# A change to a kernel

A Trainium2 kernel in Tile. Each change is traced through the code before it is run; then its result is given, and at the end why.

## The inputs

From the reference program:

~~~python
D_MODEL = 1024
BATCH = 1
SEQ = 256
DEPTH = 1
D_MIX = D_MODEL
D_ATT = D_MIX // 2
ATT_HEAD_DIM = 64
ATT_HEADS = D_ATT // ATT_HEAD_DIM
D_MLSTM = D_MIX - D_ATT
MLSTM_HEADS = 4
MLSTM_HEAD_DIM = D_MLSTM // MLSTM_HEADS
IN_WIDTH = 3 * D_ATT + 4 * D_MLSTM + 2 * MLSTM_HEADS
MOBA_BLOCK = 256
MOBA_TOPK = 3
MOBA_Q_CHUNK = 32
ROPE_THETA = 10000.0
MLSTM_CHUNK = 128
CONV_WIDTH = 4
N_GROUPS = 4
EXPERTS_PER_GROUP = 8
N_EXPERTS = N_GROUPS * EXPERTS_PER_GROUP
TOP_K_EXPERTS = 2
D_EXPERT = 512
MOE_BLOCK_ROWS = 256
NORM_EPS = 1e-6
NEG_INF = -1e30
DEPTH_2 = 2
N_MIXERS = 2
GRID_W = 64
Q_BLOCK = 128
EPS = 1e-6
A_HEAD_DIM = 64
A_N_HEADS = D_MODEL // (2 * A_HEAD_DIM)
A_ROT = A_HEAD_DIM // 4
ROPE_THETA_1D = 500000.0
B_HEAD_DIM = 128
B_N_HEADS = D_MODEL // B_HEAD_DIM
B_N_KV = max(1, B_N_HEADS // 4)
B_GROUP = B_N_HEADS // B_N_KV
ROPE_THETA_AXIAL = 10000.0
D_FF = -(-8 * D_MODEL // (3 * 256)) * 256
N_A_LAYERS = (DEPTH_2 + 1) // 2
N_B_LAYERS = DEPTH_2 // 2
def setup_inputs(seed=0):
    out = dict(first_inputs(seed))
    for name, value in second_inputs(seed + 1).items():
        if name != "x":
            out[name + "_2"] = value
    return out
def setup_inputs(seed=0):
    import zlib
    import numpy as np
    out = dict(_drawn_inputs(seed))
    spreads = {}
    factors = {'norm1_g': 8.0,
     'conv_b': 8.0,
     'attn_out_g': 8.0,
     'mlstm_out_g': 8.0,
     'norm2_g': 5.324,
     'b_rg': 8.0,
     'b_re': 8.0,
     'norm_f_g': 2.743,
     'ada_b_2': 3.591,
     'norm1_g_2': 8.0,
     'norm2_g_2': 7.206,
     'a_lam_k1_2': 4.352,
     'a_lam_q2_2': 64.0,
     'a_lam_k2_2': 200.0,
     'a_subln_g_2': 8.0,
     'b_qnorm_g_2': 8.0,
     'b_knorm_g_2': 8.0,
     'final_g_2': 7.179}
    for name, (base, spread) in spreads.items():
        noise = np.random.default_rng([zlib.crc32(name.encode()), seed]).standard_normal(out[name].shape)
        drawn = base * np.exp(spread * noise) if base else spread * noise
        out[name] = jnp.asarray(drawn.astype(out[name].dtype))
    for name, factor in factors.items():
        out[name] = (out[name] * factor).astype(out[name].dtype)
    return out
~~~

## The kernel

This version passes the check below. Parts that the changes do not touch are left out, as marked.

~~~python
import math
from contextlib import ExitStack
import numpy as np
import concourse.bass as bass
import concourse.tile as tile
from concourse import mybir
from concourse._compat import with_exitstack
F32 = mybir.dt.float32
F32R = mybir.dt.float32r
BF = mybir.dt.bfloat16
I32 = mybir.dt.int32
U32 = mybir.dt.uint32
AF = mybir.ActivationFunctionType
OP = mybir.AluOpType
AX = mybir.AxisListType
T, D = 256, 1024
TT, DC = T // 128, D // 128
EPS = 1e-6
NEG = -1e30
NE, CAP, FE = 32, 32, 512
FF = 2816
UNIT = 4096
RING = 4
AHEAD = 1
RING2, RINGC = 4, 1
OVERFLOW_AT = 4
FIN = ((0, 6), (6, 11))
FOUT = ((0, 3), (3, 6))
C_ID, C_IOTA, C_IOTAE, C_N = 0, 128, 160, 192
A_ONEH, A_FREQ, A_N = 0, 512, 544
X_CA, X_SA, X_CX, X_SX, X_N = 0, 16, 32, 160, 288
B_ID, B_TRI, B_MASK, B_MASKT, B_ONE, B_N = 0, 128, 256, 384, 512, 640
# ... lines 33 to 67 left out
    def cols(w):
        n = w.shape[1] // 512
        return cc(w.reshape(DC, 128, n, 512).transpose(2, 1, 0, 3)).reshape(n, 128, UNIT)
    def rows(w):
        k = w.shape[0] // 128
        w = w.reshape(k, 128, D).transpose(1, 0, 2)
        return cc(w).reshape(128, k * D)
    quads = ((0, 1), (3, 4), (2, 5))
    def ada(w):
        w = w.reshape(DC, 128, 6, 2, 512)
        q = np.stack([w[:, :, list(v)] for v in quads])
        q = q.reshape(3, 4, 2, 128, 4, 512).transpose(0, 1, 3, 2, 4, 5)
        return cc(q).reshape(3, 4, 128, UNIT)
    def pc(v):
        return v.reshape(-1, 128).T
    def mcol(b, n1, n2):
        b = b.reshape(6, D)
        return np.concatenate([pc(b[0]), pc(b[1]), pc(n1), pc(b[3]), pc(b[4]), pc(n2)], 1)
# ... lines 86 to 110 left out
    def up(w):
        w = w.reshape(8, 4, 4, 2, 128, FE).transpose(0, 2, 4, 3, 1, 5)
        return cc(w).reshape(8, 4, 128, UNIT)
# ... lines 114 to 133 left out
def block_pair_kernel(ctx: ExitStack, tc: tile.TileContext, d, out, stop=None):
# ... lines 135 to 137 left out
    def mk(pool, shape, dt, tag, **kw):
        cnt[0] += 1
        return pool.tile(shape, dt, tag=tag, name=f"{tag}_{cnt[0]}", **kw)
    def new_pool(name, side="left"):
        st = ExitStack()
        return st.enter_context(tc.tile_pool(name=name, bufs=1, side=side, reuse_waits="tile")), st
    heap = {}
    def tk_(k, shape, dt):
        pool, n = heap[k]
        return mk(pool, shape, dt, f"k{k}", bufs=n)
    def t1(shape, dt=F32):
        return tk_(1, shape, dt)
    def t2(shape, dt=F32):
        return tk_(2, shape, dt)
    def t4(shape, dt=F32):
        return tk_(4, shape, dt)
    base = ctx.enter_context(tc.tile_pool(name="base", bufs=1))
    sm = ctx.enter_context(tc.tile_pool(name="sm", bufs=26))
    ring = ctx.enter_context(tc.tile_pool(name="ring", bufs=RING, side="right"))
    pp = ctx.enter_context(tc.tile_pool(name="ps", bufs=4, space=bass.MemoryType.PSUM))
    def psum():
        return mk(pp, [128, 512], F32, "b")
    def psum_g():
        return mk(pp, [128, 512], F32, "g")
    def small(n, dt=F32):
        assert n <= 32
        return mk(sm, [128, 32], dt, "s")[:, :n]
    units = []
    def plan(name, aps):
        units.extend((name, ap) for ap in aps)
    def ada_units(l, q):
        return [(f"ada{l}.{q}", d["ada"][l, q, u]) for u in range(4)]
    def plan_ada(l, q):
        units.extend(ada_units(l, q))
    def plan_rows(name, ap, k):
        plan(name, [ap[:, n * UNIT:min(k * D, (n + 1) * UNIT)] for n in range((k + 3) // 4)])
    def plan_ffn(l):
        for f in range(2):
            plan(f"fin{l}", [d["fin"][l, n] for n in range(*FIN[f])])
            plan(f"fout{l}", [d["fout"][l, :, n * UNIT:min(22 * D, (n + 1) * UNIT)] for n in range(*FOUT[f])])
# ... lines 178 to 206 left out
    slots = {"pools": [(ring, RING)], "since": 0, "until": second}
    def set_slots(pools, until):
        slots.update(pools=pools, since=len(loaded), until=until)
    def prefetch(n):
        while len(loaded) < min(n, len(units)):
# ... lines 212 to 214 left out
            if i < slots["until"]:
                k = (i - slots["since"]) % sum(n for _, n in slots["pools"])
                for pool, nb in slots["pools"][::-1]:
                    if k < nb:
                        break
                    k -= nb
            w = mk(pool, [128, UNIT], F32, "w", bufs=nb)
            sy.dma_start(w[:, :ap.shape[-1]], ap)
            loaded.append((name, w))
    def take(name):
        prefetch(pos[0] + sum(n for _, n in slots["pools"]))
        got, w = loaded[pos[0]]
        assert got == name, (got, name)
        loaded[pos[0]] = None
        pos[0] += 1
        return w
    def bcast(src, offset, n):
        return bass.AP(tensor=src.tensor, offset=src.offset + offset, ap=[[0, 128], [1, n]])
# ... lines 233 to 264 left out
    RS = -1.0 / 8192
    def rsqrt1(v):
        h = small(1, I32)
        ve.tensor_scalar(h, v.bitcast(I32), 1, None, op0=OP.logical_shift_right)
        y = small(1)
        ve.tensor_scalar(y.bitcast(I32), h, -1.0, float(0x5F3759DF), op0=OP.mult, op1=OP.add)
        for three in (3.0, 12.0, 768.0):
            a = small(1)
            ve.tensor_scalar(a, y, y, v, op0=OP.mult, op1=OP.mult)
            y2 = small(1)
            ve.scalar_tensor_tensor(y2, a, -three, y, op0=OP.add, op1=OP.mult)
            y = y2
        return y
    def mean_eps(ss, n, width):
        v = small(n)
        ve.tensor_scalar(v, ss, 1.0 / width, EPS, op0=OP.mult, op1=OP.add)
        return v
    def emit(steps):
        for _ in steps:
            pass
    def weave(*flows):
        live = [[0, n, steps] for steps, n in flows]
        while live:
            f = min(live, key=lambda f: (f[0] + 0.5) / f[1])
            f[0] += 1
            if next(f[2], live) is live:
                live.remove(f)
    def attention(n, ready, score, value, norm, turn, turn_ready=lambda: True):
        held, late = [], []
        def values():
            p, i, e = held.pop(0)
            value(p, i, e)
            if i == n - 1:
                late.append((p, norm(p)))
        for p in range(4):
            while not ready(p):
                yield
            for i in range(n):
                held.append((p, i, score(p, i)))
                if len(held) > AHEAD:
                    values()
                if late and i >= n // 2 and turn_ready():
                    turn(*late.pop(0))
                yield
# ... lines 309 to 315 left out
    def ada(l, q, ps):
        for u in range(4):
            w = take(f"ada{l}.{q}").rearrange("p (a j n) -> p a j n", a=2, j=4)
            for a in range(2):
                k = 2 * u + a
                for j in range(4):
                    te.matmul(ps[32 * j:32 * j + 32, :], scb[min(l, 1)][:, k, :], w[:, a, j, :],
                              start=k == 0, stop=k == DC - 1)
            yield
    def shift_scale(l, q, col, ps):
        yield from ada(l, q, ps)
        m = t2([128, 512])
        se.copy(m, ps)
        p2 = psum().rearrange("p (c n) -> p c n", c=4)
        for c in range(4):
            te.transpose(p2[:, c, :], m[:, c * 128:(c + 1) * 128], ident)
        ve.tensor_add(col.rearrange("p (j c) -> p j c", j=4), p2[:, :, 0:128:32].rearrange("p c j -> p j c"),
                      mcol[:, l, q, 0:16].rearrange("p (j c) -> p j c", j=4))
        ve.scalar_tensor_tensor(col[:, 8:16], col[:, 8:16], 1.0, mcol[:, l, q, 16:24], op0=OP.add, op1=OP.mult)
    def new_col(q):
        return mk(base, [128, 16], F32, f"col{q}")
    def gates(l, m, ps):
        po.memset(m, 0.0)
        po.dma_start(m[0:128:32, :], d["brow"][l])
        yield from ada(l, 2, ps)
        ve.tensor_add(m, ps, m)
    def spread(m, *gs):
        for j in range(4):
            po.partition_broadcast(gs[j // 2][:, j % 2 * 512:(j % 2 + 1) * 512], m[32 * j:32 * j + 1, :])
    parts = [None, 5]
    def split(w):
        wh = mk(parts[0], [128, 512], F32R, "wh", bufs=parts[1])
        wl = mk(parts[0], [128, 512], F32R, "wl", bufs=parts[1])
        se.copy(wh, w)
        ve.tensor_sub(wl, w, wh.bitcast(F32))
        return wh, wl
    def mm3(ps, ah, al, bh, bl, first, last):
        te.matmul(ps, ah, bh, start=first, stop=False, skip_group_check=True)
        te.matmul(ps, ah, bl, start=False, stop=False, skip_group_check=True)
        te.matmul(ps, al, bh, start=False, stop=last, skip_group_check=True)
    def halves(tag="", pool=None):
        return tuple([mk(pool or parts[0], [128, T], F32R, f"{tag}{n}{k}") for k in range(DC)] for n in ("hi", "lo"))
    def dense(w, hi, lo, evict):
        pss = [psum_g() for _ in range(TT)]
        for k in range(DC):
            wh, wl = split(w[:, k * 512:(k + 1) * 512])
            for t in range(TT):
                s = slice(t * 128, (t + 1) * 128)
                mm3(pss[t], hi[k][:, s], lo[k][:, s], wh, wl, k == 0, k == DC - 1)
            yield
        for t in range(TT):
            evict(t, pss[t])
    def dense_t(w, hi, lo, evict, bank):
        pss = [bank(), bank()]
        for k in range(DC):
            wh, wl = split(w[:, k * 512:(k + 1) * 512])
            for c in range(4):
                o = pss[c // 2][:, (c % 2) * T:(c % 2 + 1) * T]
                cs_ = slice(c * 128, (c + 1) * 128)
                mm3(o, wh[:, cs_], wl[:, cs_], hi[k], lo[k], k == 0 and c % 2 == 0, k == DC - 1 and c % 2 == 1)
            yield
        for i in range(2):
            evict(i, pss[i])
    def rows_into(w, ks, hi, lo, acc, first, last, lead=0, late=None):
        flush = late is None
        late = [] if flush else late
        def piece(t, n, i, c, wh, wl):
            s = slice(t * 128, (t + 1) * 128)
            mm3(acc[t][c], hi[i][:, s], lo[i][:, s], wh, wl, i == first, i == last)
        for n, i in enumerate(ks):
            for c in range(2):
                z = (n, i, c, *split(w[:, n * D + c * 512:n * D + (c + 1) * 512]))
                piece(0, *z)
                late.append(z)
                if len(late) > lead:
                    piece(1, *late.pop(0))
                yield
            flush = flush or i == last
        while flush and late:
            piece(1, *late.pop(0))
    def transpose_pairs(src, ks, evict):
        for k0 in range(0, len(ks), 2):
            ps = psum().rearrange("p (a n) -> p a n", a=2)
            for a in range(2):
                k = ks[k0 + a]
                for t in range(TT):
                    te.transpose(ps[:, a, t * 128:(t + 1) * 128], src[t][:, k * 128:(k + 1) * 128], ident)
            for a in range(2):
                evict(ks[k0 + a], ps[:, a, :])
    def modulate_into(hi, lo, col):
        def f(k, ps):
            a, b = col[:, 8 + k:9 + k], col[:, k:k + 1]
            se.activation(hi[k], ps, AF.Identity, bias=b, scale=a)
            full = t1([128, T])
            ve.tensor_scalar(full, ps, a, b, op0=OP.mult, op1=OP.add)
            po.tensor_sub(lo[k], full, hi[k].bitcast(F32))
        return f
    def scale_into(hi, lo, gain):
        def f(k, ps):
            a = gain(k)
            if a is None:
                se.copy(hi[k], ps)
                ve.tensor_sub(lo[k], ps, hi[k].bitcast(F32))
            else:
                se.activation(hi[k], ps, AF.Copy, scale=a)
                ve.scalar_tensor_tensor(lo[k], ps, a, hi[k].bitcast(F32), op0=OP.mult, op1=OP.subtract)
        return f
    def turn_into(hi, lo, gain, done, nh, k0=0):
        def f(p, oc):
            ps = psum()[:, :nh * T].rearrange("p (h n) -> p h n", h=nh)
            for t in range(TT):
                for h in range(nh):
                    te.transpose(ps[:, h, t * 128:(t + 1) * 128], oc[:, t, h, :], ident)
            for h in range(nh):
                scale_into(hi, lo, gain)(k0 + nh * p + h, ps[:, h, :])
            done.extend(range(k0 + nh * p, k0 + nh * (p + 1)))
        return f
    def out_proj(name, hi, lo, acc, done):
        late = []
        for u in range(2):
            w = take(name)
            for k in range(4 * u, 4 * u + 4):
                while not k in done:
                    yield
                yield from rows_into(w[:, k % 4 * D:(k % 4 + 1) * D], [k], hi, lo, acc, 0, 7, 3 * (k > 5), late)
    def rms_of(src):
        junk = t2([128, D], BF)
        ss = small(1)
        se.activation(junk, src, AF.Square, accum_out=ss)
        return rsqrt1(mean_eps(ss, 1, D))
    def normed(t, h):
        ve.tensor_scalar(h, x[t], rms_of(x[t]), RS, op0=OP.mult, op1=OP.mult)
        return h
    def add_gated(t, n, ps, g):
        s = slice(n * 512, (n + 1) * 512)
        tmp = t2([128, 512])
        ve.tensor_mul(tmp, ps, g[:, s])
        ve.tensor_add(x[t][:, s], x[t][:, s], tmp)
    def finish_with(t):
        sy.dma_start(out[t * 128:(t + 1) * 128], x[t])
    def head_norm(v, nh, w, dst, pre=None):
        sq = t2([128, 512])[:, :nh * w].rearrange("p (h e) -> p h e", h=nh)
        se.activation(sq, v, AF.Square)
        ss = small(nh)
        ve.reduce_sum(ss, sq, axis=AX.X)
        if pre is not None:
            ve.tensor_mul(ss, ss, pre)
            ve.tensor_mul(ss, ss, pre)
        r = rsqrt(mean_eps(ss, nh, w), nh)
        if pre is not None:
            ve.tensor_mul(r, r, pre)
        ve.tensor_mul(dst, v, r[:, :, None].to_broadcast([128, nh, w]))
    def rope_to(dst, src, cs1, cs2, shape):
        n = math.prod(shape[1:])
        def tmp():
            v = t1([128, 256])[:, :n]
            return v.rearrange("p (a b c) -> p a b c", a=shape[1], b=shape[2]) if len(shape) == 4 else v.rearrange(
                "p (a b) -> p a b", a=shape[1])
# ... lines 474 to 499 left out
    se.dma_start(con_a, d["const_a"])
    gates_w = t2([128, DC * 64])
    se.dma_start(gates_w, d["w_gate"])
    post = mk(paa, [128, TT], I32, "pos")
# ... lines 504 to 515 left out
    MG = 12582912.0
# ... lines 517 to 543 left out
    def store_q(dst, t, p2):
        se.activation(dst[:, :, t * 128:(t + 1) * 128], p2, AF.Copy, scale=0.125)
    def store_k(dst, t, p2):
        s = slice(t * 128, (t + 1) * 128)
        n = dst.shape[1]
        se.copy(dst[0:64, 0:n:2, s], p2[0:64])
        ve.tensor_copy(dst[64:128, 1:n:2, s], p2[64:128])
    def transpose4(r):
        p2 = psum().rearrange("p (a n) -> p a n", a=4)
        for a in range(4):
            te.transpose(p2[:, a, :], r[:, a * 128:(a + 1) * 128], ident)
        return p2
    def ev_qk(dst, store):
        def f(t, ps):
            rt = t2([128, 512])
            r = rt.rearrange("p (h e) -> p h e", h=8)
            v = ps.rearrange("p (h e) -> p h e", h=8)
            cs_ = tuple(z[:, t, None, :].to_broadcast([128, 8, 32]) for z in (cos1, sin1))
            rope_to((r[:, :, 0:32], r[:, :, 32:64]), (v[:, :, 0:32], v[:, :, 32:64]), cs_, cs_, [128, 8, 32])
            store(dst, t, transpose4(rt))
        return f
    fill_col = new_col(1)
    gm = t2([128, 512])
    def modulation():
        yield from gates(0, gm, psum_g())
        yield from shift_scale(0, 1, fill_col, psum_g())
# ... lines 570 to 575 left out
    for k in range(DC):
        s = slice(k * 64, k * 64 + 36)
        mm3(psg[:36, :T], gh[:, s], gl[:, s], hi[k], lo[k], k == 0, k == DC - 1)
    gz, gr, ge, gy = t2([128, 3 * 128]), t1([128, T]), t1([128, T]), t1([128, 128])
    for z in (gz, gr, ge, gy):
        po.memset(z, 0.0)
    def g4():
        return t1([4, T])
# ... lines 584 to 619 left out
    def load(v, src):
        tc.keep_in_program_order(po.dma_start(v, src))
        return v
# ... lines 623 to 639 left out
    def score(p, t):
# ... lines 641 to 644 left out
        for a in range(2):
            te.matmul(ps[:, a, :nk], qT[:, p, t * 128:(t + 1) * 128], kT[:, 2 * p + a, :nk], start=True, stop=False)
            te.matmul(ps[:, a, nk - 128:nk], idb, maskb, start=False, stop=True)
        ve.reduce_max(nmx[p][:, 2 * t:2 * t + 2], ps[:, :, :nk], axis=AX.X, negate=True)
        pr = mk(paa, [128, 2, T], F32, "pr", bufs=2)
        for a in range(2):
            i = slice(2 * t + a, 2 * t + a + 1)
            se.activation(pr[:, a, :nk], ps[:, a, :nk], AF.Exp, bias=nmx[p][:, i], accum_out=den[p][:, i])
        return pr
    def value(p, t, pr):
# ... lines 655 to 657 left out
        for a in range(2):
            for k in range(t + 1):
                te.transpose(p2[:, a, k, :], pr[:, a, k * 128:(k + 1) * 128], ident)
        pT = mk(paa, [128, 2, 2, 128], F32, "pT", bufs=2)
        se.copy(pT[:, :, :t + 1], p2[:, :, :t + 1])
        for a in range(2):
# ... lines 664 to 667 left out
    def result():
        return mk(paa, [128, TT, 1, 128], F32, "oc", bufs=2)
    def norm(p):
        oc = result()
        rd = small(4)
        ve.reciprocal(rd, den[p])
        head_norm(outs[p], 4, 64, oc.rearrange("p t o (h e) -> p (t o h) e", h=2), rd)
        return oc
    qkm = mk(paa, [128, DC, T], F32, "qkm")
    def conv_work(n):
        def ev(i, ps):
            for a in range(2):
                c = 4 * n + 2 * i + a
                u = ps[:, a * T:(a + 1) * T]
                acc = qkm[:, c, :]
                se.activation(acc, u, AF.Identity, bias=conv[:, c, 4:5], scale=conv[:, c, 3:4])
                for j in range(3):
                    z = 3 - j
                    ve.scalar_tensor_tensor(acc[:, z:], u[:, :T - z], conv[:, c, j:j + 1], acc[:, z:],
                                            op0=OP.mult, op1=OP.add)
            if n == 1 and i == 1:
                se.activation(qkm, qkm, AF.Silu)
        yield from dense_t(take("w_in"), hi, lo, ev, psum_g)
# ... lines 691 to 693 left out
    acc, done = [], []
    stage = {"vx": False}
    def dense_work():
        for n in range(2):
# ... lines 698 to 711 left out
    def mscore(h, t):
# ... lines 713 to 715 left out
        te.matmul(ps[:, 0, 0:n], con_a[:, A_ONEH + h * 128:A_ONEH + (h + 1) * 128], gz[:, z0:z0 + n],
                  start=True, stop=False)
        te.matmul(ps[:, 0, n - 128:n], idb, masktb, start=False, stop=True)
        for b in range(t + 1):
            te.matmul(ps[:, 1, b * 128:(b + 1) * 128], qkm[:, 4 + h, b * 128:(b + 1) * 128],
                      qkm[:, h, t * 128:(t + 1) * 128], start=True, stop=True)
        ex = mk(paa, [128, 2, T], F32, "pr", bufs=2)[:, 0, :]
        for b in range(t + 1):
            c = (0,) if t == 0 else (4, 1)
# ... lines 725 to 728 left out
    def mvalue(h, t, ex):
        if t == 0:
            mouts[h] = psum()[:, 0:260].rearrange("p (t e) -> p t e", t=2)
        for b in range(t + 1):
            te.matmul(mouts[h][:, t, :], ex[:, b * 128:(b + 1) * 128], vx[:, b, h, :], start=b == 0, stop=b == t)
    def mnorm(h):
        oc = result()
        dn, dm, dr = small(2), small(2), small(2)
        se.activation(dn[:, :, None], mouts[h][:, :, 128:129], AF.Abs)
        ve.tensor_max(dm, dn, gcol[:, 2:4, h])
        ve.reciprocal(dr, dm)
        head_norm(mouts[h][:, :, 0:128], 2, 128, oc.rearrange("p t o e -> p (t o) e"), dr)
        return oc
    turn_heads = turn_into(oh, ol, lambda k: og[:, k:k + 1], done, 1, 4)
    def mturn(h, oc):
        ve.tensor_mul(oc[:, :, 0, :], oc[:, :, 0, :], so[0][:, :, h * 128:(h + 1) * 128])
        turn_heads(h, oc)
    def mixers():
        yield from attention(2, lambda p: True, score, value, norm,
                             turn_into(oh, ol, lambda k: og[:, k:k + 1], done, 1))
        while not stage["vx"]:
            yield
        yield from attention(2, lambda h: True, mscore, mvalue, mnorm, mturn, lambda: len(so) > 0)
    weave((mixers(), 22), (dense_work(), 52))
    heap[2] = (pa, 2)
    attn_a.close()
    ring2, ring2_close = new_pool("ring2", "right")
    set_slots([(ring, RING), (ring2, RING2)], second)
    prefetch(pos[0] + RING + RING2)
    for t in range(TT):
        for c in range(2):
            add_gated(t, c, acc[t][c], g1)
    phase_a.close()
    if stop == "a":
        ring2_close.close()
        for t in range(TT):
            finish_with(t)
        return
    col = fill_col
    pb, phase_b = new_pool("pb")
    heap.update({1: (pb, 2), 2: (pb, 3), 4: (pb, 1)})
    wr = mk(pb, [128, DC, 36], F32, "wr")
    br = mk(pb, [128, 36], F32, "br")
    po.dma_start(wr, d["w_r"].rearrange("p (c k) -> p c k", k=36))
    po.dma_start(br, bcast(d["b_r"], 0, 36))
    shift = t4([128, DC, 128])
    ve.tensor_copy(shift, col[:, 0:DC, None].to_broadcast([128, DC, 128]))
    ps = psum()
    for k in range(DC):
        te.matmul(ps[:, 0:36], shift[:, k, :], wr[:, k, :], start=k == 0, stop=k == DC - 1)
    ve.tensor_add(br, br, ps[:, 0:36])
    hT = mk(pb, [128, TT, DC, 128], F32, "xg", bufs=2)
    lgs, rs = [], []
    for t in range(TT):
        for c in range(2):
            ps = psum().rearrange("p (a n) -> p a n", a=4)
            for a in range(4):
                k = 4 * c + a
                te.transpose(ps[:, a, :], x[t][:, k * 128:(k + 1) * 128], ident)
                if a % 2:
                    se.activation(hT[:, t, k, :], ps[:, a, :], AF.Copy, scale=col[:, 8 + k:9 + k])
                else:
                    ve.tensor_scalar(hT[:, t, k, :], ps[:, a, :], col[:, 8 + k:9 + k], None, op0=OP.mult)
        r = small(1)
        ve.tensor_scalar(r, rms_of(x[t]), RS, None, op0=OP.mult)
        rs.append(r)
        ps = psum()
        for k in range(DC):
            te.matmul(ps[:, 0:36], hT[:, t, k, :], wr[:, k, :], start=k == 0, stop=k == DC - 1)
        lg = mk(pb, [128, 40], F32, f"lg{t}")
        po.memset(lg[:, 4:8], -3.0e38)
        ve.scalar_tensor_tensor(lg[:, 0:4], ps[:, 0:4], r, br[:, 0:4], op0=OP.mult, op1=OP.add)
        ve.scalar_tensor_tensor(lg[:, 8:40], ps[:, 4:36], r, br[:, 4:36], op0=OP.mult, op1=OP.add)
        lgs.append(lg)
    Mb, W = [], []
    for t in range(TT):
        g8, gi = small(8), small(8, U32)
        ve.max(g8, lgs[t][:, 0:8])
        ve.max_index(gi, g8, lgs[t][:, 0:8])
        ng, gs, gw = small(1), small(1), small(1)
        ve.tensor_scalar(ng, g8[:, 0:1], -1.0, None, op0=OP.mult)
        gex = small(4)
        se.activation(gex, lgs[t][:, 0:4], AF.Exp, bias=ng, accum_out=gs)
        ve.reciprocal(gw, gs)
        gif = small(1)
        ve.tensor_copy(gif, gi[:, 0:1])
        g4h = small(4)
        ve.tensor_scalar(g4h, con[:, C_IOTAE:C_IOTAE + 4], gif, NEG * 1.5, op0=OP.not_equal, op1=OP.mult)
        el = small(32)
        ve.tensor_add(el.rearrange("p (g e) -> p g e", g=4), lgs[t][:, 8:40].rearrange("p (g e) -> p g e", g=4),
                      g4h[:, :, None].to_broadcast([128, 4, 8]))
        e8, ei = small(8), small(8, U32)
        ve.max(e8, el)
        ve.max_index(ei, e8, el)
        ne, es, er = small(1), small(1), small(1)
        ve.tensor_scalar(ne, e8[:, 0:1], -1.0, None, op0=OP.mult)
        ex2 = small(2)
        se.activation(ex2, e8[:, 0:2], AF.Exp, bias=ne, accum_out=es)
        ve.reciprocal(er, es)
        w2_ = small(2)
        ve.tensor_scalar(w2_, ex2, gw, er, op0=OP.mult, op1=OP.mult)
        eif = small(2)
        ve.tensor_copy(eif, ei[:, 0:2])
        o1, o2 = small(32), small(32)
        ve.tensor_scalar(o1, con[:, C_IOTAE:C_IOTAE + 32], eif[:, 0:1], None, op0=OP.is_equal)
        ve.tensor_scalar(o2, con[:, C_IOTAE:C_IOTAE + 32], eif[:, 1:2], None, op0=OP.is_equal)
        mb = mk(pb, [128, 32], BF, f"mb{t}")
        ve.tensor_add(mb, o1, o2)
        Mb.append(mb)
        wt = mk(pb, [128, 32], F32, f"wt{t}")
        ve.tensor_scalar(wt, o1, w2_[:, 0:1], None, op0=OP.mult)
        ve.scalar_tensor_tensor(wt, o2, w2_[:, 1:2], wt, op0=OP.mult, op1=OP.add)
        W.append(wt)
    rank = []
    for t in range(TT):
        ps = psum()
        if t:
            te.matmul(ps[:, 0:32], oneb, Mb[0], start=True, stop=False)
        te.matmul(ps[:, 0:32], trib, Mb[t], start=t == 0, stop=True)
        rk = mk(pb, [128, NE], F32, f"rank{t}")
        ve.scalar_tensor_tensor(rk, ps[:, 0:32], 1.0, Mb[t], op0=OP.add, op1=OP.mult)
        rank.append(rk)
    h2h, h2l = [], []
    for t in range(TT):
        hh = mk(pb, [128, D], F32R, f"h2h{t}")
        hl = mk(pb, [128, D], F32R, f"h2l{t}")
        se.activation(hh, x[t], AF.Copy, scale=rs[t])
        ve.scalar_tensor_tensor(hl, x[t], rs[t], hh.bitcast(F32), op0=OP.mult, op1=OP.subtract)
        h2h.append(hh)
        h2l.append(hl)
    def dispatch(rank, s):
        E = slice(8 * s, 8 * s + 8)
        xg = mk(pb, [128, DC, 256], F32, "xg", bufs=2)
        pwT = mk(pb, [128, 2, T], F32, "pwT", bufs=2)
        P = []
        for t in range(TT):
            p = mk(pb, [128, 8, CAP], F32R, f"P{t}")
            ve.tensor_tensor(p, rank[t][:, E, None].to_broadcast([128, 8, CAP]),
                             con[:, None, C_IOTA:C_IOTA + CAP].to_broadcast([128, 8, CAP]), op=OP.is_equal)
            P.append(p)
        for k in range(DC):
            if k % 2 == 0:
                ps = psum().rearrange("p (a n) -> p a n", a=2)
            n = 0
            for t in range(TT):
                for z in (h2h[t], h2l[t]):
                    te.matmul(ps[:, k % 2, :], z[:, k * 128:(k + 1) * 128], P[t], start=n == 0, stop=n == 3)
                    n += 1
            if k % 2:
                se.activation(xg[:, k, :], ps[:, 1, :], AF.Identity, bias=col[:, k:k + 1], scale=col[:, 8 + k:9 + k])
            else:
                ve.tensor_scalar(xg[:, k, :], ps[:, 0, :], col[:, 8 + k:9 + k], col[:, k:k + 1], op0=OP.mult, op1=OP.add)
        ps = psum().rearrange("p (a n) -> p a n", a=2)
        for t in range(TT):
            pw = t1([128, 8, CAP])
            ve.tensor_mul(pw, P[t].bitcast(F32), W[t][:, E, None].to_broadcast([128, 8, CAP]))
            for a in range(2):
                te.transpose(ps[:, a, t * 128:(t + 1) * 128], pw[:, 4 * a:4 * a + 4, :], ident)
        se.copy(pwT, ps)
        return xg, pwT
    def expert_up(g, xg, up):
        pss = []
        for nm in ("w1", "w3"):
            ps = psum_g()
            for k in range(DC):
                for j in range(4):
                    c0 = (g % 2 * 4 + j) * CAP
                    te.matmul(ps[32 * j:32 * j + 32, :], xg[:, k, c0:c0 + CAP], up(nm, k, j),
                              start=k == 0, stop=k == DC - 1)
            pss.append(ps)
        sg = t2([128, FE])
        se.activation(sg, pss[0], AF.Silu)
        ve.tensor_mul(sg, pss[1], sg)
        hT = t2([128, 4, 128])
        se.copy(hT, transpose4(sg))
        return hT
    def expert_down(g, hT, pwT, down):
        ys = [psum_g(), psum_g()]
        for f in range(4):
            for hf in range(2):
                for j in range(4):
                    te.matmul(ys[hf][32 * j:32 * j + 32, :], hT[:, f, 32 * j:32 * j + 32], down(f, j, hf),
                              start=f == 0, stop=f == 3)
        yg = t4([128, D])
        for hf in range(2):
            s = slice(hf * 512, (hf + 1) * 512)
            ve.tensor_mul(yg[:, s], ys[hf], g2[:, s])
            for t in range(TT):
                ps = psum()
                te.matmul(ps, pwT[:, g % 2, t * 128:(t + 1) * 128], yg[:, s], start=True, stop=True)
                ve.tensor_add(x[t][:, s], x[t][:, s], ps)
    def overflow():
        ps = psum()
        for t in range(TT):
            te.matmul(ps[:, 0:32], oneb, Mb[t], start=t == 0, stop=t == TT - 1)
        most = small(1)
        ve.reduce_max(most, ps[:, 0:32], axis=AX.X)
        m1 = small(1, I32)
        ve.tensor_scalar(m1, most, -1.0, None, op0=OP.add)
        more = mk(pb, [128, 1], I32, "more")
        ve.tensor_scalar(more, m1, 5, None, op0=OP.logical_shift_right)
        n_more = nc.values_load(more[0:1, 0:1], min_val=0, max_val=(T - 1) // CAP)
        later = [mk(pb, [128, NE], F32, f"later{t}") for t in range(TT)]
        for t in range(TT):
            ve.tensor_copy(later[t], rank[t])
        def piece(nm, g, u, c):
            w = t2([128, 512])
            sy.dma_start(w, d[nm][g, u, :, c * 512:(c + 1) * 512])
            return w
        with tc.If(n_more > 0):
            with tc.For_i(0, n_more):
                for t in range(TT):
                    ve.tensor_scalar(later[t], later[t], -float(CAP), None, op0=OP.add)
                for g in range(8):
                    if g % 2 == 0:
                        xg, pwT = dispatch(later, g // 2)
                    hT = expert_up(g, xg, lambda nm, k, j: piece(nm, g, k // 2, k % 2 * 4 + j))
                    expert_down(g, hT, pwT, lambda f, j, hf: piece("w2", g, f, 2 * j + hf))
    nxt = dispatch(rank, 0)
    for g in range(8):
        if False:
            overflow()
        if g % 2 == 0:
            xg, pwT = nxt
        held = {}
        def unit(nm, u, g=g, held=held):
            if (nm, u) not in held:
                held[nm, u] = take(f"{nm}.{g}")
            return held[nm, u]
        hT = expert_up(g, xg, lambda nm, k, j: unit(nm, k // 2)[:, (k % 2 * 4 + j) * 512:(k % 2 * 4 + j + 1) * 512])
        if g % 2 == 0 and g < 6:
            nxt = dispatch(rank, g // 2 + 1)
        if g == 6:
            gf = mk(pb, [128, D], F32, "xg", bufs=2)
            po.dma_start(gf, bcast(d["gf"], 0, D))
        expert_down(g, hT, pwT, lambda f, j, hf: unit("w2", f)[:, (2 * j + hf) * 512:(2 * j + hf + 1) * 512])
    ring2_close.close()
    if stop == "b":
        phase_b.close()
        for t in range(TT):
            finish_with(t)
        return
    ringc, _ = new_pool("ringc", "right")
    ctx.enter_context(_)
    set_slots([(ring, RING), (ringc, RINGC)], len(units))
    rows_, rows_close = new_pool("rows", "right")
    xn = []
    for t in range(TT):
        u = mk(rows_, [128, D], F32, f"xn{t}")
        ve.tensor_mul(u, x[t], gf)
        junk = t2([128, D], BF)
        s1, s2 = small(1), small(1)
        se.activation(junk, x[t], AF.Square, accum_out=s1)
        junk = t2([128, D], BF)
        se.activation(junk, u, AF.Square, accum_out=s2)
        r1 = small(1)
        ve.tensor_scalar(r1, rsqrt1(mean_eps(s1, 1, D)), RS, None, op0=OP.mult)
        s3 = small(1)
        ve.tensor_scalar(s3, s2, r1, r1, op0=OP.mult, op1=OP.mult)
        r2 = small(1)
        ve.tensor_scalar(r2, rsqrt1(mean_eps(s3, 1, D)), r1, RS, op0=OP.mult, op1=OP.mult)
        se.activation(x[t], u, AF.Copy, scale=r1)
        ve.tensor_scalar(u, u, r2, None, op0=OP.mult)
        xn.append(u)
    phase_b.close()
    pc, phase_c = new_pool("pc")
    ctx.enter_context(phase_c)
    parts[:] = [pc, 4]
    heap.update({1: (pc, 7), 2: (pc, 3)})
    col0 = new_col(0)
    emit(shift_scale(1, 0, col0, psum_g()))
    def new_tiles(pool, nt):
        def exps():
            return mk(pool, [128, 2, T], F32, "pr", bufs=2)
        def exps_t():
            return mk(pool, [128, nt, 128], F32, "pT", bufs=2)
        return exps, exps_t
    def pair_result(pool):
        return mk(pool, [128, TT, 2, 128], F32, "oc", bufs=2)
    def diff_attention(pool, hi, lo, fill):
        exps, exps_t = new_tiles(pool, 2)
        kTs = [mk(pool, [128, 4, T], F32, f"kT{i}") for i in range(3)]
        for k in kTs:
            po.memset(k, 0.0)
        qTs, vs = [], []
        def project_qk():
            q = mk(pool, [128, 2, T], F32, "qT", bufs=3)
            k = kTs[len(qTs) % 3]
            def ev(t, ps):
                rt = mk(pool, [128, 512], F32, "rt", bufs=2)
                r = rt.rearrange("p (h e) -> p h e", h=8)
                v = ps.rearrange("p (h e) -> p h e", h=8)
                se.copy(r[:, :, 16:64], v[:, :, 16:64])
                cs_ = tuple(con_x[:, None, o + 8 * t:o + 8 * t + 8].to_broadcast([128, 8, 8]) for o in (X_CA, X_SA))
                rope_to((r[:, :, 0:8], r[:, :, 8:16]), (v[:, :, 0:8], v[:, :, 8:16]), cs_, cs_, [128, 8, 8])
                p2 = transpose4(rt)
                store_q(q, t, p2[:, 0:2])
                store_k(k, t, p2[:, 2:4])
            yield from dense(take("aqkv"), hi, lo, ev)
            qTs.append(q)
            next(fill)
        def project_v():
            v = mk(pool, [128, TT, 512], F32, "vh", bufs=2)
            yield from dense(take("aqkv"), hi, lo, lambda t, ps: se.copy(v[:, t, :], ps))
            vs.append(v)
            next(fill)
        def project():
            yield from project_qk()
            yield from project_qk()
            yield from project_v()
            yield from project_qk()
        nmx, den, outs = {}, {}, {}
        def score(p, i):
            h, t = i // 2, i % 2
            if i == 0:
                nmx[p], den[p] = small(8), small(8)
            ps = psum().rearrange("p (a n) -> p a n", a=2)
            for a in range(2):
                te.matmul(ps[:, a, :], qTs[p][:, h, t * 128:(t + 1) * 128], kTs[p % 3][:, 2 * h + a, :],
                          start=True, stop=True)
            c = [slice(4 * a + 2 * t + h, 4 * a + 2 * t + h + 1) for a in range(2)]
            ve.reduce_max(nmx[p][:, 2 * i:2 * i + 2], ps, axis=AX.X, negate=True)
            pr = exps()
            for a in range(2):
                se.activation(pr[:, a, :], ps[:, a, :], AF.Exp, bias=nmx[p][:, 2 * i + a:2 * i + a + 1],
                              accum_out=den[p][:, c[a]])
            rd, cf = small(1), small(1)
            ve.reciprocal(rd, den[p][:, c[1]])
            ve.tensor_scalar(cf, rd, den[p][:, c[0]], nlam, op0=OP.mult, op1=OP.mult)
            ve.scalar_tensor_tensor(pr[:, 0, :], pr[:, 1, :], cf, pr[:, 0, :], op0=OP.mult, op1=OP.add)
            return pr
        def value(p, i, pr):
            h, t = i // 2, i % 2
            if i == 0:
                outs[p] = psum().rearrange("p (i e) -> p i e", i=4)
            p2 = psum().rearrange("p (k n) -> p k n", k=4)
            for k in range(2):
                te.transpose(p2[:, k, :], pr[:, 0, k * 128:(k + 1) * 128], ident)
            pT = exps_t()
            se.copy(pT, p2[:, 0:2, :])
            v0 = (2 * p + h) % 4 * 128
            for k in range(2):
                te.matmul(outs[p][:, 2 * t + h, :], pT[:, k, :], vs[p // 2][:, k, v0:v0 + 128], start=k == 0, stop=k == 1)
        def norm(p):
            oc = pair_result(pool)
            rd = small(4)
            ve.reciprocal(rd, den[p][:, 0:4])
            head_norm(outs[p], 4, 128, oc.rearrange("p t h e -> p (t h) e"), rd)
            return oc
        emit(project_qk())
        emit(project_v())
        return project(), 38, 4, lambda p: len(qTs) > p and len(vs) > p // 2, score, value, norm
    def axial_attention(pool, hi, lo, fill):
        exps, exps_t = new_tiles(pool, 4)
        axc = {}
        for i in (1, 0):
            for t in range(TT):
                for nm, o in (("c", 0), ("s", X_SX - X_CX)):
                    for z in range(2):
                        v = mk(pool, [128, 2, 32], F32, f"ax{i}{t}{nm}{z}")
                        po.tensor_mul(v, grid[:, o + 64 * t:o + 64 * t + 64].rearrange("p (a c) -> p a c", a=2),
                                      qk_g[:, i, :].rearrange("p (a b c) -> p a b c", a=2, b=2)[:, :, z, :])
                        if i == 0:
                            po.tensor_scalar(v, v, 128.0 ** -0.5, None, op0=OP.mult)
                        axc[i, t, nm, z] = v
        kT = mk(pool, [128, 2, T], F32, "kT")
        vb = mk(pool, [128, TT, 256], F32, "vb")
        qTs = []
        def norm_rope(srcs, nh, i, store):
            ss = small(TT * nh)
            for t in range(TT):
                sq = mk(pool, [128, 512], F32, "rt", bufs=3)[:, :nh * 128].rearrange("p (h e) -> p h e", h=nh)
                se.activation(sq, srcs[t], AF.Square)
                ve.reduce_sum(ss[:, t * nh:(t + 1) * nh], sq, axis=AX.X)
            r = rsqrt(mean_eps(ss, TT * nh, 128), TT * nh)
            for t in range(TT):
                qn = mk(pool, [128, 512], F32, "rt", bufs=3)[:, :nh * 128].rearrange("p (h e) -> p h e", h=nh)
                ve.tensor_mul(qn, srcs[t], r[:, t * nh:(t + 1) * nh, None].to_broadcast([128, nh, 128]))
                rt = mk(pool, [128, 512], F32, "rt", bufs=3)
                v4 = qn.rearrange("p h (a b c) -> p h a b c", a=2, b=2)
                r4 = rt[:, :nh * 128].rearrange("p (h a b c) -> p h a b c", h=nh, a=2, b=2)
                cs1, cs2 = (tuple(axc[i, t, nm, z][:, None].to_broadcast([128, nh, 2, 32]) for nm in "cs")
                            for z in range(2))
                rope_to((r4[:, :, :, 0], r4[:, :, :, 1]), (v4[:, :, :, 0], v4[:, :, :, 1]), cs1, cs2, [128, nh, 2, 32])
                p2 = psum().rearrange("p (a n) -> p a n", a=4)
                for a in range(nh):
                    te.transpose(p2[:, a, :], rt[:, a * 128:(a + 1) * 128], ident)
                se.copy(store[:, :, t * 128:(t + 1) * 128], p2[:, 0:nh])
        def both(evict):
            pss = []
            def f(t, ps):
                pss.append(ps)
                if t == TT - 1:
                    evict(pss)
            return f
        def ev_kv(pss):
            for t in range(TT):
                se.copy(vb[:, t, :], pss[t][:, 256:512])
            norm_rope([ps[:, 0:256].rearrange("p (h e) -> p h e", h=2) for ps in pss], 2, 1, kT)
        def project():
            q = mk(pool, [128, 4, T], F32, "qT", bufs=2)
            yield from dense(take("bqkv"), hi, lo, both(
                lambda pss: norm_rope([ps.rearrange("p (h e) -> p h e", h=4) for ps in pss], 4, 0, q)))
            qTs.append(q)
            next(fill)
        nmx, den, outs = {}, {}, {}
        def score(p, t):
            if t == 0:
                nmx[p], den[p] = small(4), small(4)
            ps = psum().rearrange("p (a n) -> p a n", a=2)
            for a in range(2):
                te.matmul(ps[:, a, :], qTs[p // 2][:, 2 * (p % 2) + a, t * 128:(t + 1) * 128], kT[:, p // 2, :],
                          start=True, stop=True)
            ve.reduce_max(nmx[p][:, 2 * t:2 * t + 2], ps, axis=AX.X, negate=True)
            pr = exps()
            for a in range(2):
                i = slice(2 * t + a, 2 * t + a + 1)
                se.activation(pr[:, a, :], ps[:, a, :], AF.Exp, bias=nmx[p][:, i], accum_out=den[p][:, i])
            return pr
        def value(p, t, pr):
            if t == 0:
                outs[p] = psum().rearrange("p (i e) -> p i e", i=4)
            p2 = psum().rearrange("p (a k n) -> p a k n", a=2, k=2)
            for a in range(2):
                for k in range(2):
                    te.transpose(p2[:, a, k, :], pr[:, a, k * 128:(k + 1) * 128], ident)
            pT = exps_t().rearrange("p (a k) n -> p a k n", a=2)
            se.copy(pT, p2)
            for a in range(2):
                for k in range(2):
                    te.matmul(outs[p][:, 2 * t + a, :], pT[:, a, k, :], vb[:, k, (p // 2) * 128:(p // 2 + 1) * 128],
                              start=k == 0, stop=k == 1)
        def norm(p):
            oc = pair_result(pool)
            rd = small(4)
            ve.reciprocal(rd, den[p])
            ve.tensor_mul(oc.rearrange("p t h e -> p (t h) e"), outs[p], rd[:, :, None].to_broadcast([128, 4, 128]))
            return oc
# ... lines 1167 to 1171 left out
    for l in range(2):
# ... lines 1173 to 1179 left out
        def modulation(l=l, gm=gm):
            yield from gates(l + 1, gm, psum_g())
            if not l:
                yield from shift_scale(1, 1, col1, psum_g())
# ... lines 1184 to 1187 left out
        def dense_work(name=("awo", "bwo")[l]):
            yield from project
            yield from fill
            g1.append(mk(pool, [128, D], F32, ("vh", "qT")[l], bufs=2))
            spread(gm, g1[0], g2)
            acc.extend([psum_g(), psum_g()] for _ in range(TT))
            yield from out_proj(name, oh, ol, acc, done)
# ... lines 1195 to 1217 left out
                def ev_up(i, ps, n=n):
                    sg = t1([128, T])
                    se.activation(sg, ps[:, 0:T], AF.Silu)
                    ve.tensor_mul(sg, ps[:, T:2 * T], sg)
                    h = mk(pf, [128, T], F32R, f"fh{len(fh)}")
                    se.copy(h, sg)
                    w = mk(pf, [128, T], F32R, f"fl{len(fl)}")
                    po.tensor_sub(w, sg, h.bitcast(F32))
                    fh.append(h)
                    fl.append(w)
# ... lines 1228 to 1251 left out
def kernel(**inputs):
    import concourse.bacc as bacc
    from concourse.bass_utils import run_bass_kernel_spmd
    arrays = {f"in_{k}_dram": v for k, v in lay_out(inputs).items()}
    nc = bacc.Bacc("TRN2", target_bir_lowering=False, num_devices=1)
    d = {}
    for k, a in arrays.items():
        d[k[3:-5]] = nc.dram_tensor(k, a.shape, mybir.dt.from_np(a.dtype), kind="ExternalInput").ap()
    out = nc.dram_tensor("out_0_dram", (T, D), F32, kind="ExternalOutput").ap()
# ... lines 1261 to 1265 left out
~~~

## The check

Each version is built for the chip and then run in the instruction-level simulator with its race detector on. The run must end, and the outputs must be finite and agree with the reference within bounds. A version can fail by a data race, a semaphore race, a deadlock, NaN or inf, wrong values, a read of memory that it has not written, or a refusal by the build. The simulator fills memory that was never written with NaN and refuses most reads of bytes that still belong to an earlier tile. Tile gives a tile its slot at its first write; tiles of one tag take their slots in the order in which the code first writes them, while other ready work may be reordered; a deadlock over slots is found when the kernel is built.

## Change 1, to the kernel above

~~~diff
--- before.py
+++ after.py
@@ -932,7 +932,7 @@
         for t in range(TT):
             ve.tensor_copy(later[t], rank[t])
         def piece(nm, g, u, c):
-            w = t2([128, 512])
+            w = mk(pb, [128, 512], F32, "piece", bufs=2)
             sy.dma_start(w, d[nm][g, u, :, c * 512:(c + 1) * 512])
             return w
         with tc.If(n_more > 0):
@@ -946,7 +946,7 @@
                     expert_down(g, hT, pwT, lambda f, j, hf: piece("w2", g, f, 2 * j + hf))
     nxt = dispatch(rank, 0)
     for g in range(8):
-        if False:
+        if g == OVERFLOW_AT:
             overflow()
         if g % 2 == 0:
             xg, pwT = nxt
~~~

### Trace

1. Hunk one: `piece` in `overflow` takes `w` from pool `pb`, tag "piece", bufs=2, [128, 512] F32 (2 KiB a slot, 4 KiB in all), instead of the three-slot tag "k2". Hunk two: `if False` becomes `if g == OVERFLOW_AT`, with `OVERFLOW_AT = 4`. It emits `overflow()` once, between g=3 and g=4: tiles `more`, `later0`, `later1`, a `values_load`, and an `If` around a `For_i`. The loop body reuses tags xg, pwT, P0, P1, k1, k2, k4, b and g.

2. Pieces: does each fit its read? In `expert_up`, k=0, j=0 gives `piece("w1", g, 0, 0)`, columns 0:512. For k=7, j=3 it gives u=3, c=7, columns 3584:4096 of 4096. The resident path slices `(k % 2 * 4 + j) * 512` of unit `k // 2`, the same bytes. For w2, f and `2 * j + hf` match as well. One matmul reads each piece before the next but one is written: piece 0 has slot 0, piece 1 slot 1, piece 2 waits for matmul 0. Nothing later in that chain is needed by matmul 0, so two slots advance. Tile places the DMA-to-matmul wait and the write-after-read wait.

3. Can "xg" (two slots) deadlock? Writers in order: `hT`, dispatch 0 (before the loop), dispatch 1 (at g=0), dispatch 2 (at g=2), then the overflow dispatches. At g=4 `nxt` holds dispatch 2, unread until `expert_up` of g=4, after the block. Dispatch 1's tile was last read by `expert_up` at g=3, so one slot is free. The first overflow tile takes it, and its last reader is `expert_up` of inner g=1. The second, at inner g=2, is written after that reader. Slots come from a free pool, so it takes the same slot, and likewise at g=4 and g=6. One free slot is enough.

4. "pwT": dispatch 2's is live, dispatch 1's was last read in `expert_down` g=3. Inner g=1's `expert_down` ends before the inner g=2 dispatch writes. The same count holds. P0 and P1 have one slot each and are dead after each `dispatch`.

5. k2 has three slots: in `expert_up`, `sg` then `hT`; only `hT` lives into `expert_down`. k4 has `yg`, one slot, last read by the eight-bank-sized products within the same call. PSUM g: two banks in `expert_up`, two in `expert_down`, out of four. PSUM b: short-lived banks. All of them drain.

6. Could a ring load straddle the block and be stuck? `take` prefetches to pos+8 with eight slots, so the newest load waits for the unit before the one taken. That unit's matmuls were written earlier, outside the `If`. Part of `prefetch` is left out; the printed lines show no wait on anything after the block.

7. Loop count: `most` is the largest expert count, from ones times `Mb`, the same on all partitions. `m1 = most - 1`, shifted right by 5: 32 gives 0, 33 gives 1, 64 gives 1, 65 gives 2, 256 gives 7, equal to `max_val` (255 // 32). The add writes an I32 tile and the shift then reads integers. Each name is written before it is read.

8. Values: `later` starts as a copy of `rank`, and each trip subtracts 32 before dispatch. Rank is `(ps + 1) * Mb`. A row whose rank is one past the first 32 falls where the first row did; non-members go from 0 to -32 and below, further from the compared range. The iota contents lie in omitted constants. Trip 2 reads rows 65 to 96. Already served rows go to 0 or below, outside the same range that excludes non-members. Both x updates accumulate into `x[t]`, while dispatch reads `h2h`, `h2l`, so the place of the addition, at g=4 rather than at another g, affects only rounding order.

9. Space: the growth is 4096 for piece, 256 for later, 32 for more: 4384 bytes. Printed pb: xg 16384, pwT 4096, P 2048, h2 16384, k4 4096, k2 6144, k1 2048, wr 1152, br 160, lg 320, mb 128, wt 256, rank 256, sum 53472. Rings: 131072. sm: 3328. With the growth, 192256. The Trainium skill's SBUF page gives about 208 KiB usable, 212992 bytes, leaving 20736 for `base`, whose allocations are mostly omitted. Known parts such as x at 8192 and g2 at 4096 fit, but the total cannot be formed.

10. Weighing: no ordering, slot or value fault follows from the printed lines. The riskiest access is overflow's write of "xg" while `nxt` is pending; it is closed by `if g == OVERFLOW_AT` with 4, an even trip, where `xg, pwT = nxt` has not yet run and the odd predecessor has released the other slot. What remains is an SBUF total near the limit. The forecast is a pass.

Verdict before the run: it passes the check (chance of passing: 77 in 100).

### Result

The version deadlocked.

~~~text
DeadlockException: Deadlock detected!
Tile xg_811_3179 (needed by I-3164, BassTileConditionalBlock from kernel.py::938) is waiting for a slot of tag 'xg' of pool 'pb' (bufs=2); only 1 of that tag's slots is held (by xg_759_2871), but this control-flow block can't start until as many are free as its body uses.
Tile w_1721_5966 (needed by I-5967, InstDMACopy from kernel.py::222) is waiting for a slot of tag 'w' of pool 'ring' (bufs=4); all of that tag's slots are held by w_1720_5956, w_788_3040, w_789_3050, w_790_3060.
Tile w_1725_5997 (needed by I-5998, InstDMACopy from kernel.py::222) is waiting for a slot of tag 'w' of pool 'ring2' (bufs=4); all of that tag's slots are held by w_796_3082, w_797_3092, w_798_3102, w_799_3112.
If the tiles on a line above must be live at the same time, raise bufs= for their tag or give some of them another tag.
  line 1261, in kernel: with tile.TileContext(nc) as tc:
~~~

## Trying a fix

The first line says that the conditional block cannot start: its body uses both slots of tag "xg" of `pb`, and `xg_759_2871` holds one. That tile is `nxt`, written by `dispatch(rank, 2)` at g=2 and read only by `expert_up` at g=4, after the block. `if g == OVERFLOW_AT` set this off. Four inner dispatches rotate through two slots, and the block must find both free at its start. "pwT" has the same count: one held, two used. The `w` lines follow: the eight held ring tiles are g=4's first eight units, whose matmuls stand behind the block. A repair must leave both tags unheld at the block. Postponing dispatch 2 until after `overflow()` does so without more SBUF; separate tags would add 10240 bytes even with one slot each.

~~~diff
--- before.py
+++ after.py
@@ -949,4 +949,5 @@
         if g == OVERFLOW_AT:
             overflow()
+            nxt = dispatch(rank, g // 2)
         if g % 2 == 0:
             xg, pwT = nxt
@@ -957,5 +958,5 @@
             return held[nm, u]
         hT = expert_up(g, xg, lambda nm, k, j: unit(nm, k // 2)[:, (k % 2 * 4 + j) * 512:(k % 2 * 4 + j + 1) * 512])
-        if g % 2 == 0 and g < 6:
+        if g % 2 == 0 and g < 6 and g + 2 != OVERFLOW_AT:
             nxt = dispatch(rank, g // 2 + 1)
         if g == 6:
~~~

At g=4 dispatches 0 and 1 are fully read, so "xg" and "pwT" each offer two slots to the block. Dispatch 2 is then written after it and read by g=4 and g=5; dispatch 3 and `gf` keep their former order. "P0", "P1", "k1", "k2", "k4" and both PSUM tags carry no tile across the block. No tile is added. The remaining risk is a fault hidden by the deadlock, in the loop's values or synchronisation; a pass is likely. Chance of passing: 85 in 100.

The patched version passed the check.

The run confirms that the patch cures the deadlock for the check and that the version with the block switched on passes; it was not run on a chip. The expert counts are not printed, so whether the loop's body was executed is not shown. The cause's "read only by `expert_up` at g=4" is false: g=5 reads the same tile. "A repair must leave both tags unheld" is too strong: by the message's rule, separate tags for the block's dispatches would also remove this claim on the held tags, though no run tried them. The patch gives up dispatch 2's overlap with the expert work of g=2 and g=3. No run tested either hunk alone.

## Why change 1 failed

The deciding rule comes from the message: a control-flow block can start only when each tag has as many free slots as its body uses for the tiles first written in it. Here the body uses both "xg" slots, although its tiles could have reused one slot in turn. In the passing kernel shown first, `if False:` kept the block from being emitted at all, and the early dispatch had nothing to block.

The patch cures the fault for the check. The late dispatch builds the same operands: the block subtracts from `later` and leaves `rank` as it was, and `dispatch` does not read `x[t]`.

On a chip. The build stops while the instructions are being ordered, so no program exists and nothing reaches a chip.

The trace in hindsight. Step 3 found the right tag and the right live tile, then closed with "One free slot is enough." It assumed that each write inside the block could claim a slot in turn, as in straight-line code. Putting `nxt = dispatch(rank, g // 2 + 1)` beside `with tc.If(n_more > 0):` would have raised the question of whether the block enters as a unit.

Step 4 repeats the error for `pwT`. Step 10 carries both over: it calls the access closed by `if g == OVERFLOW_AT`, where `xg, pwT = nxt` has not yet run, but the pending tiles are read by g=4 and g=5, after the block, so they are still live when the block has to start. The patched version removes them from that point.

Step 5 speaks of "eight-bank-sized products"; `expert_down` makes four such products into `psum()`, two halves by two values of t. The byte sums of step 9 recount correctly.

To carry over. When a control-flow block stands between a tile's write and its last reader, count for each tag all the slots that the body uses for the tiles first written in it, and require that many free at entry. A count that reuses one slot in turn inside the body is not sufficient.
